# A change to a kernel

A Trainium2 kernel in raw Bass. Each change is traced through the code before it is run; then its result is given, and at the end why.

## The inputs

From the reference program:

~~~python
D_MODEL = 1024
BATCH = 1
SEQ = 512
DEPTH = 2
N_A = DEPTH // 2
N_B = DEPTH - N_A
N_HEADS = 16
HEAD_DIM = D_MODEL // N_HEADS
D_FF = 4 * D_MODEL
CONV_W = 3
Q_BLOCK = 128
N_MOD = 6
EPS = 1e-6
kernel_name = "yoco_shortconv_fox_adaln_trunk"
_drawn_inputs = setup_inputs
def setup_inputs(seed: int = 0) -> dict:
    key = jax.random.key(seed)
    ks = jax.random.split(key, 24)
    D, H, hd, FF = D_MODEL, N_HEADS, HEAD_DIM, D_FF
    nrm = lambda k, shape, s: jax.random.normal(k, shape, jnp.float32) * s
    gain = lambda k, shape: 1.0 + 0.05 * jax.random.normal(k, shape, jnp.float32)
    return {
        "x": nrm(ks[0], (BATCH, SEQ, D), 1.0),
        "c": nrm(ks[1], (BATCH, D), 1.0),
        "ada_w": nrm(ks[2], (DEPTH, D, N_MOD * D), 0.5 * D ** -0.5),
        "ada_b": nrm(ks[3], (DEPTH, N_MOD * D), 0.1),
        "norm_mix_g": gain(ks[4], (DEPTH, D)),
        "norm_mlp_g": gain(ks[5], (DEPTH, D)),
        "sc_w_in": nrm(ks[6], (N_A, D, 3 * D), D ** -0.5),
        "sc_conv": nrm(ks[7], (N_A, CONV_W, D), CONV_W ** -0.5),
        "sc_w_out": nrm(ks[8], (N_A, D, D), D ** -0.5),
        "kv_norm_g": gain(ks[9], (D,)),
        "w_kv": nrm(ks[10], (D, 2 * D), D ** -0.5),
        "k_norm_g": gain(ks[11], (hd,)),
        "w_f": nrm(ks[12], (D, H), 0.5 * D ** -0.5),
        "b_f": jax.random.uniform(ks[13], (H,), jnp.float32, 1.0, 6.0),
        "q_w": nrm(ks[14], (N_B, D, D), D ** -0.5),
        "q_norm_g": gain(ks[15], (N_B, hd)),
        "o_w": nrm(ks[16], (N_B, D, D), D ** -0.5),
        "mlp_w1": nrm(ks[17], (DEPTH, D, FF), D ** -0.5),
        "mlp_w2": nrm(ks[18], (DEPTH, FF, D), FF ** -0.5),
    }
def setup_inputs(seed=0):
    import zlib
    import numpy as np
    out = dict(_drawn_inputs(seed))
    spreads = {}
    factors = {'kv_norm_g': 8.0, 'k_norm_g': 8.0, 'w_f': 8.0, 'q_norm_g': 8.0}
    for name, (base, spread) in spreads.items():
        noise = np.random.default_rng([zlib.crc32(name.encode()), seed]).standard_normal(out[name].shape)
        drawn = base * np.exp(spread * noise) if base else spread * noise
        out[name] = __import__('jax').numpy.asarray(drawn.astype(out[name].dtype))
    for name, factor in factors.items():
        out[name] = (out[name] * factor).astype(out[name].dtype)
    return out
~~~

## The kernel

This version passes the check below. Parts that the changes do not touch are left out, as marked.

~~~python
from contextlib import ExitStack
import concourse.bass as bass
from concourse import mybir
F32 = mybir.dt.float32
F32R = mybir.dt.float32r
BF16 = mybir.dt.bfloat16
ALU = mybir.AluOpType
ACT = mybir.ActivationFunctionType
AX_X = mybir.AxisListType.X
P = 128
D = 1024
T = 512
KT = D // P
TT = T // P
FF = 4 * D
CH = FF // D
HEADS = 16
HD = D // HEADS
# ... lines 19 to 21 left out
MASKED = -1e30
WIN = 0
WOUT = WIN + 3 * KT
MLP0 = WOUT + KT
KVQ = MLP0 + 2 * CH * KT
OUT = KVQ + 3 * KT
MLP1 = OUT + KT
BLOCKS = MLP1 + 2 * CH * KT
GROUP = 4
QUARTERS = 4
X_BANK = [0, 1, 2, 3, 7, 7, 7, 7]
ADA_STEPS = [(0, 1, 2, 3, 4)] + 3 * [tuple(range(KT - 1))]
ADA_DIRECT = [tuple(k for k in range(KT) if k not in steps) for steps in ADA_STEPS]
STEP_NO = {(q, k): n for n, (q, k) in enumerate((q, k) for q in range(QUARTERS) for k in ADA_STEPS[q])}
DIRECT_NO = {(q, k): n for n, (q, k) in enumerate((q, k) for q in range(QUARTERS) for k in ADA_DIRECT[q])}
KVQ_ORDER = [("k", 0), ("v", 0), ("k", 1), ("q", 0), ("q", 1), ("v", 1)]
KVQ_ORDER += [(kind, j) for j in range(2, KT) for kind in "kqv"]
BLOCK_OF = {name: KVQ + n for n, name in enumerate(KVQ_ORDER)}
NORM_ORDER = [(kind, j) for j in range(KT) for kind in "kq"]
NORM_OF = {name: n for n, name in enumerate(NORM_ORDER)}
SQUARE_OF = {name: n for n, name in enumerate(name for name in KVQ_ORDER if name[0] != "v")}
KVQ_BANK = {(kind, j): 1 if kind == "k" else (0, 2)[(kind == "v") ^ j % 2] for kind, j in KVQ_ORDER}
KVQ_BANK["k", 1] = 7
MISC = 3
SUM_BANK = {name: MISC for name in KVQ_ORDER}
# ... lines 47 to 52 stand in the diff
P_COLS = P * TT * (TT + 1) // 2
LOGITS_AT = {0: (4, 0), 1: (4, 2 * P), 2: (5, 0), 3: (6, 0)}
Q_TILES = (3, 2, 1, 0)
PT_AT = {0: 1, 1: 5, 3: 8, 2: 9}
PT_BLOCKS = 11
def yoco_trunk(nc, x_in, c_in, ada_w, ada_b, norm_mix_g, norm_mlp_g, sc_w_in, sc_conv, sc_w_out,
               kv_norm_g, w_kv, k_norm_g, w_f, b_f, q_w, q_norm_g, o_w, mlp_w1, mlp_w2, out):
    top = [-(-nc.sbuf_base // 64) * 64]
    def at(name, shape, dt, offset):
        return nc.alloc_sbuf_tensor_at(name, shape, dt, offset=offset)
    def size(shape, dt):
        n = 2 if dt == BF16 else 4
        for s in shape[1:]:
            n *= s
        return -(-n // 64) * 64
    def new(name, shape, dt):
        offset = top[0]
        top[0] += size(shape, dt)
        return at(name, shape, dt, offset)
    def region(nbytes):
        offset = top[0]
        top[0] += nbytes
        return offset
    def stacked(offset, specs):
        made = []
        for name, shape, dt in specs:
            made.append(at(name, shape, dt, offset))
            offset += size(shape, dt)
        return made
    x = new("x", [P, KT, T], F32)
    act3 = [P, KT, T]
    region_h = region(2 * size(act3, F32))
    h_hi, h_lo = stacked(region_h, [("h_hi", act3, F32R), ("h_lo", act3, F32R)])
    region_g = region(2 * size(act3, F32))
    g_hi, g_lo = stacked(region_g, [("g_hi", act3, F32R), ("g_lo", act3, F32R)])
    ada_first, = stacked(region_g, [("ada_first", [P, 2, KT, 2, D // QUARTERS], F32)])
    out_lo, out_hi = stacked(region_g, [("out_lo", [P, GROUP, KT, P], F32R), ("out_hi", [P, GROUP, KT, P], F32R)])
    out_raw, = stacked(region_g, [("out_raw", [P, GROUP, KT, P], F32)])
    region_kv = region(4 * size(act3, F32))
    region_o = region_kv + 2 * size(act3, F32)
    (keys, queries, pt_hi, pt_lo, probs) = stacked(region_kv, [
        ("keys", [P, 2, 2, T], F32R), ("queries", [P, 2, 2, T], F32R),
        ("pt_hi", [P, PT_BLOCKS, P], F32R), ("pt_lo", [P, PT_BLOCKS, P], F32R),
        ("probs", [P, P_COLS], F32)])
    o_hi, o_lo = stacked(region_o, [("o_hi", act3, F32R), ("o_lo", act3, F32R)])
    z, ada_acc, ada_raw = stacked(region_kv, [
        ("z", [P, KT, T + CONV - 1], F32), ("ada_acc", [P, NMOD * D], F32),
        ("ada_raw", [P, 2, 2 * D], F32)])
    x_rows, = stacked(region_kv, [("x_rows", [P, TT, D], F32)])
    x_unit, = stacked(region_kv + size([P, KT, T + CONV - 1], F32) + size([P, NMOD * D], F32), [("x_unit", [P, TT, D], F32)])
    early_lo, = stacked(region_kv + size([P, KT, T + CONV - 1], F32) + size([P, NMOD * D], F32)
                        + size([P, TT, D], F32), [("early_lo", [P, KT, P], F32R)])
    y_rows, = stacked(region_kv, [("y_rows", [P, KT, TT, P], F32)])
    wf_hi, wf_lo, wf_raw, fg_u, fg_l, fg_f, fg_p = stacked(region_o, [
        ("wf_hi", [P, KT, P], F32R), ("wf_lo", [P, KT, P], F32R), ("wf_raw", [P, KT, HEADS], F32),
        ("fg_u", [HEADS, T], F32), ("fg_l", [HEADS, T], F32),
        ("fg_f", [HEADS, T], F32),
        ("fg_p", [HEADS, T], BF16)])
    f_parts, = stacked(region_o + 2 * size(act3, F32) - size([P, T], F32), [("f_parts", [96, T], F32R)])
    region_w = region(2 * size([P, GROUP, KT, P], F32))
    w_lo, w_hi = stacked(region_w, [("w_lo", [P, GROUP, KT, P], F32R), ("w_hi", [P, GROUP, KT, P], F32R)])
    raw, = stacked(region_w, [("raw", [P, GROUP, KT, P], F32)])
    rms = new("rms", [P, T], F32)
    ssum = new("ssum", [P, T], F32)
    region_qk = region(2 * size([P, 2, T], F32))
    ta, ty = stacked(region_qk, [("ta", [P, 2, T], F32), ("ty", [P, 2, T], F32)])
    qk, = stacked(region_qk, [("qk", [P, 2, 2, T], F32R)])
# ... lines 120 to 131 stand in the diff
    neg_f = new("neg_f", [96, T], BF16)
    rows_a = new("rows_a", [ROWS, P], F32)
    rows_b = new("rows_b", [2 * NMOD * KT, P], F32)
    cols = new("cols", [P, ROWS], F32)
    ada_bias = new("ada_bias", [P, 2 * NMOD * KT], F32)
    mod = new("mod", [P, 2 * NMOD * KT], F32)
    gains = new("gains", [P, 4, KT], F32)
    c_act = new("c_act", [P, KT], F32)
    c_tmp = new("c_tmp", [P, KT], F32)
    q_gain = new("q_gain", [P, 1], F32)
    k_gain = new("k_gain", [P, 1], F32)
    eps_col = new("eps_col", [P, 1], F32)
    tok = new("tok", [P, 4, TT], F32)
    bf_col = new("bf_col", [HEADS, 1], F32)
    neg_max = new("neg_max", [P, 2 * TT], F32)
    p_sum = new("p_sum", [P, 2 * TT], F32)
    p_inv = new("p_inv", [P, 2 * TT], F32)
    assert top[0] <= nc.sbuf_usable_end, top[0]
    def mcol(layer, part, j):
        k = (layer * NMOD + part) * KT
        return mod[:, k + j:k + j + 1] if isinstance(j, int) else mod[:, bass.ds(j + k, 1)]
    def hs_slot(j, cols):
        return (tc, ta)[j // 2 % 2][:, j % 2, cols]
    def tile3(t, j):
# ... lines 156 to 158 left out
    with ExitStack() as ctx:
        bank = [ctx.enter_context(nc.psum_tensor(f"bank{i}", [P, T], F32)) for i in range(8)]
        def sem(name):
            return ctx.enter_context(nc.semaphore(name))
# ... lines 163 to 171 left out
        consts = sem("consts")
# ... lines 173 to 190 left out
        unit_turned = sem("unit_turned")
        x_turned = sem("x_turned")
        x_ok = sem("x_ok")
        sq_ok = sem("sq_ok")
        half_done = sem("half_done")
        half_ok = sem("half_ok")
        sq_half = sem("sq_half")
        ss_ok = sem("ss_ok")
        norm_pe = sem("norm_pe")
        norm_y = sem("norm_y")
        norm_v = sem("norm_v")
        norm_ok = sem("norm_ok")
        hs_ok = sem("hs_ok")
        hh_ok = sem("hh_ok")
        h_ok = sem("h_ok")
        hi_ok = sem("hi_ok")
        lo_ok = sem("lo_ok")
        pe_done = sem("pe_done")
        bank_free = sem("bank_free")
        conv0 = sem("conv0")
        conv1 = sem("conv1")
        conv2 = sem("conv2")
        pad_ok = sem("pad_ok")
        g_hi_ok = sem("g_hi_ok")
# ... lines 215 to 220 stand in the diff
        normed = sem("normed")
        v_copied = sem("v_copied")
        k_hi_ok = sem("k_hi_ok")
        k_ok = sem("k_ok")
        v_turned = sem("v_turned")
        v_hi_ok = sem("v_hi_ok")
        v_ok = sem("v_ok")
        wf_hi_ok = sem("wf_hi_ok")
        wf_ok = sem("wf_ok")
        wf_zero = sem("wf_zero")
        fg_pe = sem("fg_pe")
        fg_act = sem("fg_act")
        fg_sum = sem("fg_sum")
        fg_ok = sem("fg_ok")
        pads_ok = sem("pads_ok")
        q_hi_ok = sem("q_hi_ok")
        q_ok = sem("q_ok")
        keys_in = [sem("keys_in0"), sem("keys_in1")]
        queries_in = [sem("queries_in0"), sem("queries_in1")]
        s_ok = sem("s_ok")
        max_ok = sem("max_ok")
        exp_ok = sem("exp_ok")
        p_ok = sem("p_ok")
        t_ok = sem("t_ok")
# ... lines 245 to 257 left out
        HALF = [slice(0, T // 2), slice(T // 2, T)]
        ALL = slice(0, T)
# ... lines 260 to 268 left out
        OWN = [slice(0, HD), slice(HD, P)]
        @block.sync
        def _(sp):
# ... lines 272 to 300 left out
            for half in range(2):
                sp.dma_start(rows_a[R_KN:R_KN + 1, half * HD:(half + 1) * HD],
                             k_norm_g.rearrange("(a n) -> a n", a=1)).then_inc(rows_more, 16)
                sp.dma_start(rows_a[R_QN:R_QN + 1, half * HD:(half + 1) * HD], q_norm_g).then_inc(rows_more, 16)
# ... lines 305 to 350 left out
            def head_keys(j, half):
                own, other, h = OWN[half], OWN[1 - half], 2 * j + half
# ... lines 353 to 355 left out
                copy(keys[own, :, half, :], qk[own, :, 1, :]).then_inc(keys_in[half], 16)
                copy(keys[other, 0, half, :], qk[own, 0, 1, :]).then_inc(keys_in[half], 16)
# ... lines 358 to 361 left out
            def head_queries(j, half):
                own, other, h = OWN[half], OWN[1 - half], 2 * j + half
# ... lines 364 to 366 left out
                copy(queries[own, :, half, :], qk[own, 0:1, 0, :].broadcast_to([HD, 2, T])).then_inc(queries_in[half], 16)
                copy(queries[other, 0, half, :], qk[own, 1, 0, :]).then_inc(queries_in[half], 16)
# ... lines 369 to 407 left out
                sp.dma_start(out[0].rearrange("(t p) d -> p t d", p=P)[:, :, j * P:(j + 1) * P],
                             y_rows[:, j, :, :]).then_inc(out_done, 16)
            sp.wait_ge(out_done, 16 * KT)
        @block.gpsimd
        def _(pool):
            steps = [0]
            def link(ins):
                steps[0] += 1
                ins.then_inc(pool_step, 1)
                pool.wait_ge(pool_step, steps[0])
            counted = {}
            def after(ins, signal):
                counted[signal.name] = counted.get(signal.name, 0) + 1
                ins.then_inc(signal, 1)
                pool.wait_ge(signal, counted[signal.name])
            def diagonal(t):
                link(pool.memset(t[:], 0.0))
                after(pool.affine_select(out=t[:], in_=t[:], compare_op=ALU.not_equal, fill=1.0, base=0,
                                         pattern=[[-1, P]], channel_multiplier=1), consts)
            diagonal(ident)
            after(pool.memset(eps_col[:], EPS), consts)
            after(pool.memset(ones[:], 1.0), consts)
            after(pool.memset(ada_acc[:, 2 * D:], 0.0), acc_zero)
            diagonal(ident_b)
            link(pool.memset(mask_b[:], 0.0))
            after(pool.affine_select(out=mask_b[:], in_=mask_b[:], compare_op=ALU.is_ge, fill=MASKED,
                                     base=0, pattern=[[-1, P]], channel_multiplier=1), consts)
            link(pool.memset(ones_head[:], 0.0))
            for half in range(2):
                own = slice(half * HD, (half + 1) * HD)
                after(pool.memset(ones_head[own, own], 1.0 / HD), consts)
            after(pool.memset(neg_f[:], 0.0), consts)
            for two in range(NMOD // 2):
                pool.wait_ge(ada_turned, 4 * two + 4)
                after(pool.memset(ada_acc[:, two * 2 * D:(two + 1) * 2 * D], 0.0), acc_zero)
            pool.wait_ge(ada_turned, ADA_ALL)
            pool.dma_start(wf_raw[:], w_f.rearrange("(k p) h -> p k h", p=P)).then_inc(wf_loaded, 16)
            after(pool.memset(wf_hi[:].bitcast(F32), 0.0), wf_zero)
            after(pool.memset(wf_lo[:].bitcast(F32), 0.0), wf_zero)
            for half in range(2):
                other, one = OWN[1 - half], OWN[1 - half].start
                after(pool.memset(keys[other, 1, half, :].bitcast(F32), 0.0), pads_ok)
                link(pool.memset(queries[other, 1, half, :].bitcast(F32), 0.0))
                after(pool.memset(queries[one:one + 3, 1, half, :].bitcast(F32), 1.0), pads_ok)
            after(pool.memset(pt_hi[:, 0, :].bitcast(F32), 0.0), pads_ok)
            after(pool.memset(pt_lo[:, 0, :].bitcast(F32), 0.0), pads_ok)
            f = fg_f[:]
            pool.wait_ge(fg_sum, 1)
            link(pool.tensor_copy(neg_f[0:HEADS, :], f))
            link(pool.tensor_tensor(fg_u[:], f, neg_f[0:HEADS, :], ALU.subtract))
            link(pool.tensor_copy(neg_f[32:32 + HEADS, :], fg_u[:]))
            link(pool.tensor_copy(fg_p[:], fg_u[:]))
            link(pool.tensor_tensor(neg_f[64:64 + HEADS, :], fg_u[:], fg_p[:], ALU.subtract))
            pool.tensor_copy(f_parts[:], neg_f[:]).then_inc(fg_ok, 1)
        @block.tensor
        def _(pe):
            mm, turn = nc.tensor.matmul, nc.tensor.transpose
            def products(out, weights_hi, weights_lo, hi, lo, k, cols=ALL):
                mm(out[:, cols], weights_hi, hi[:, k, cols], start=(k == 0), stop=False)
                mm(out[:, cols], weights_hi, lo[:, k, cols], start=False, stop=False)
                return mm(out[:, cols], weights_lo, hi[:, k, cols], start=False, stop=(k == KT - 1))
# ... lines 469 to 492 left out
            def norm_sum(n, half):
                out, cols = bank[4][:, 0:T // 2], HALF[half]
# ... lines 495 to 497 left out
                mm(out, ones[:], ssum[:, cols], start=True, stop=False)
                pe.wait_ge(sq_half, norm_no(n, half))
                mm(out, ones[:], tb[:, 1 - half, cols], start=False, stop=True).then_inc(norm_pe, 1)
# ... lines 501 to 549 left out
            pe.wait_ge(consts, C_ONES)
# ... lines 551 to 564 left out
            def quarter_direct(q):
                if q:
                    pe.wait_ge(ada_red, q)
                for k in ADA_DIRECT[q]:
                    pe.wait_ge(ada_in[q % 2][k], 16 * (q // 2 + 1))
                    for n in range(4):
                        one = mm(bank[6][:, n:n + 1], ada_first[:, q % 2, k, n // 2, n % 2 * P:(n % 2 + 1) * P],
# ... lines 572 to 574 left out
            def quarter_sum(q):
                pe.wait_ge(ada_stepped, STEP_NO[q, ADA_STEPS[q][-1]] + 1)
                for n in range(4):
                    c = n // 2 * KT + 2 * q + n % 2
                    one = mm(bank[6][:, n:n + 1], ada_acc[:, c * P:(c + 1) * P], ones[:, 0:1], start=False,
# ... lines 580 to 678 left out
                ready = down_ready(CH - 1)
                for j in range(KT if final else KT - SPLIT):
                    if not final and j % GROUP == 0:
                        at_group = ADA_L1 + 4 * (j // GROUP + 1)
                        ada_turn(at_group, at_group + 4)
                    dense(g + 4 * (CH - 1) + 2 + j // GROUP, j % GROUP, g_hi, g_lo, ready if j == 0 else None,
                          y_turn(j - 1) if final and j else None)
            def y_turn(j):
                def go():
                    pe.wait_ge(bank_free, BLOCKS - KT + j + 1)
                    if j >= 2:
                        pe.wait_ge(y_ok, j - 1)
                    for t in range(TT):
                        v = turn(bank[4 + j % 2][:, t * P:(t + 1) * P], x[:, j, t * P:(t + 1) * P], ident[:])
                    v.then_inc(y_turned, 1)
                return go
            mlp(MLP0, H_MLP0, G_MLP0, 1, False)
            pe.wait_ge(ada_red, ADA_ALL)
            last_blocks(KVQ - 1, g_hi, g_lo, 2)
            EARLY, LATE = range(0, KT // 2), range(KT // 2, KT)
            def kvq(kind, j, tiles, ready=None, cols=ALL):
                b = BLOCK_OF[kind, j]
                hi, lo = (g_hi, g_lo) if kind == "q" else (h_hi, h_lo)
                last = part_of(b, b % GROUP, bank[KVQ_BANK[kind, j]], hi, lo, tiles, ready, cols)
# ... lines 703 to 711 stand in the diff
                    v = turn(bank[MISC][:, t * P:(t + 1) * P], tb[:, 0, t * P:(t + 1) * P], ident[:])
                v.then_inc(v_turned, 1)
            def logits(h):
                half = h % 2
                if h:
                    pe.wait_ge(pt_ok, 3 * h)
                for qt in Q_TILES:
                    at_bank, c0 = LOGITS_AT[qt]
                    c0 += qt * P
                    mm(bank[at_bank][:, c0:c0 + P], ident_b[:], mask_b[:], start=(qt > 0), stop=False,
                       skip_group_check=True)
                pe.wait_ge(keys_in[half], 16 * KEY_MOVES * (h // 2 + 1))
                pe.wait_ge(queries_in[half], 16 * QUERY_MOVES * (h // 2 + 1))
                for qt in Q_TILES:
                    n = max((qt + 1) * P, 2 * P)
                    q_cols = slice(qt * P, (qt + 1) * P)
                    at_bank, c0 = LOGITS_AT[qt]
                    o = bank[at_bank][:, c0:c0 + n]
                    mm(o, queries[:, 0, half, q_cols], keys[:, 0, half, 0:n], start=False, stop=False, skip_group_check=True)
                    mm(o, queries[:, 1, half, q_cols], keys[:, 1, half, 0:n], start=False, stop=True,
                       skip_group_check=True).then_inc(s_ok, 1)
            def turn_probs(h):
                pe.wait_ge(p_ok, h + 1)
                for i, tiles in enumerate(((0,), (1, 3), (2,))):
# ... lines 736 to 742 left out
            def output(h):
# ... lines 744 to 752 left out
                def add(kt, t, start=False, stop=False):
                    return mm(bank[7][:, min(kt, 2) * P:T], v_parts[:, kt, first:first + 2, :], prob_t(t, kt),
# ... lines 755 to 761 left out
            pe.wait_ge(consts, C_NEG_F)
# ... lines 763 to 773 left out
            pe.wait_ge(hn_read, NORM_OF["k", 0] + 1)
# ... lines 775 to 782 left out
            pe.wait_ge(normed, NORM_OF["q", 0] + 1)
            kvq("v", 1, range(0, 3))
            pe.wait_ge(hn_read, NORM_OF["k", 1] + 1)
# ... lines 786 to 797 left out
            pe.wait_ge(normed, NORM_OF["k", 1] + 1)
# ... lines 799 to 804 left out
            pe.wait_ge(hn_read, NORM_OF["q", 1] + 1)
            head_sum("k", 2)
            kvq("q", 2, range(5, 6))
            for i in range(1, KT - 1):
# ... lines 809 to 812 left out
                pe.wait_ge(normed, NORM_OF["q", i] + 1)
                kvq("v", nxt, range(0, 3))
                pe.wait_ge(hn_read, NORM_OF["k", nxt] + 1)
# ... lines 816 to 823 left out
                pe.wait_ge(normed, NORM_OF["k", nxt] + 1)
# ... lines 825 to 829 left out
                pe.wait_ge(hn_read, NORM_OF["q", nxt] + 1)
# ... lines 831 to 873 left out
        def _(act):
            steps = [0]
            go = nc.scalar.activation
            def link(ins):
                steps[0] += 1
                ins.then_inc(act_step, 1)
                act.wait_ge(act_step, steps[0])
            def split(g, jj, beside=0):
                g, jj = g + jj // GROUP, jj % GROUP
                act.wait_ge(raw_in[jj], 16 * g + (16 - 16 * beside))
                go(w_hi[:, jj, :, :], raw[:, jj, :, :], ACT.Copy).then_inc(hi_ok, 1)
            def split_out(s):
                act.wait_ge(out_raw_in[s], 16)
                go(out_hi[:, s, :, :], out_raw[:, s, :, :], ACT.Copy).then_inc(hi_ok, 1)
# ... lines 888 to 895 left out
            def square_tile(m, j, s):
                if not isinstance(m, int) or m >= 2:
                    act.wait_ge(ss_ok, m - 1)
                go(tb[:, s, :], tile3(x, j), ACT.Square).then_inc(sq_ok, 1)
            def norm_root(n, half, cols):
                act.wait_ge(norm_pe, norm_no(n, half))
                sums = bank[4][:, 0:cols.stop - cols.start]
                link(go(ty[:, 0, cols], sums, ACT.Ln, bias=eps_col[:], scale=1.0 / D))
                go(ty[:, 0, cols], ty[:, 0, cols], ACT.Exp, scale=-0.5).then_inc(norm_y, 1)
                go(tc[:, 0, cols], sums, ACT.Identity, bias=eps_col[:], scale=1.0 / D).then_inc(norm_v, 1)
            def h_tile(m, j, hi, shift, cols=ALL):
                act.wait_ge(hs_ok, m + 1)
                if shift is None:
                    go(hi[:, j, cols], hs_slot(j, cols), ACT.Copy).then_inc(hh_ok, 1)
                else:
                    go(hi[:, j, cols], hs_slot(j, cols), ACT.Identity, bias=shift).then_inc(hh_ok, 1)
            def half_square(n, half, i, b):
# ... lines 913 to 920 left out
                go(tb[:, s, HALF[half]], x[:, j, HALF[half]], ACT.Square).then_inc(sq_ok if i < SPLIT - 1 else sq_half, 1)
# ... lines 922 to 948 left out
            act.wait_ge(consts, C_EPS)
            act.wait_ge(ms_ok, TT)
            link(go(tok[:, 1, :], tok[:, 0, :], ACT.Ln, bias=eps_col[:], scale=1.0 / D))
            go(tok[:, 1, :], tok[:, 1, :], ACT.Exp, scale=-0.5).then_inc(norm_y, 1)
            act.wait_ge(inv_ok, 1)
            for t in range(2, TT):
                go(x_unit[:, t, :], x_rows[:, t, :], ACT.Copy, scale=tok[:, 3, t:t + 1]).then_inc(unit_rest_ok, 1)
            def first_tile(j):
# ... lines 957 to 963 left out
                go(h_hi[:, j, :], hs_slot(j, ALL), ACT.Copy).then_inc(hh_ok, 1)
            def x_tile(j):
                act.wait_ge(x_turned, j + 1)
                go(x[:, j, :], bank[X_BANK[j]][:], ACT.Copy).then_inc(x_ok, 1)
            def split_early():
                act.wait_ge(raw_in[0], 32)
                go(early_hi[:], early_raw[:], ACT.Copy).then_inc(hi_ok, 1)
# ... lines 971 to 990 left out
            def step_cg(g, jj, j):
                act.wait_ge(pe_done, 4 * g + jj + 1)
                go(z[:, bass.ds(j, 1), CONV - 1:] if not isinstance(j, int) else z[:, j:j + 1, CONV - 1:],
                   bank[jj][:].rearrange("p (a t) -> p a t", a=1), ACT.Copy).then_inc(bank_free, 1)
# ... lines 995 to 998 left out
            def step_bg(g, jj, j):
                act.wait_ge(bank_free, 4 * g + jj - 1)
                z_t = z[:, bass.ds(j, 1), CONV - 1:] if not isinstance(j, int) else z[:, j:j + 1, CONV - 1:]
                go(ta[:, jj % 2, :].rearrange("p (a t) -> p a t", a=1), z_t, ACT.Copy,
                   scale=col(cols, j + (R_CONV + 2 * KT))).then_inc(conv0, 1)
                act.wait_ge(bank_free, 4 * g + jj + 1)
                go(tile3(g_hi, j), tb[:, jj % 2, :], ACT.Copy).then_inc(g_hi_ok, 1)
# ... lines 1006 to 1018 left out
            def into_stream(first, n):
                for j in range(KT - SPLIT):
                    if first != OUT:
                        after = lambda g, jj: split(g, jj + 3)
                    else:
                        after = (lambda g, jj: split_out(jj + 2)) if j < 2 else None
                    step_proj(SQ[n], after)(first // GROUP + j // GROUP, j % GROUP, j)
# ... lines 1026 to 1030 left out
                if n == 2:
                    act.wait_ge(wf_loaded, 16)
                    act.wait_ge(wf_zero, 2)
                    go(wf_hi[:, :, 0:HEADS], wf_raw[:], ACT.Copy).then_inc(wf_hi_ok, 1)
# ... lines 1035 to 1037 left out
            def mlp(first, g_base, final):
# ... lines 1039 to 1055 left out
                def y_tile(j):
                    act.wait_ge(y_turned, j + 1)
                    go(y_rows[:, j, :, :], bank[4 + j % 2][:].rearrange("p (t f) -> p t f", f=P),
                       ACT.Copy).then_inc(y_ok, 1)
# ... lines 1060 to 1063 left out
                c = CH - 1
                groups(4 * c + g0, 2, step_up(c))
                act.wait_ge(g_ok, g_base + KT * CH)
                if final:
                    groups(4 * c + g0 + 2, 2, step_final, True)
                    y_tile(KT - 1)
                else:
                    into_stream(first + (2 * CH - 1) * KT, 2)
            mlp(MLP0, G_MLP0, False)
            norm_in_halves(2, KVQ - 1, H_KV, lambda j: None)
            def forget_gate():
                act.wait_ge(fg_pe, 1)
                go(fg_u[:], bank[0][0:HEADS, :], ACT.Identity, bias=bf_col[:]).then_inc(fg_act, 1)
                link(go(fg_l[:], bank[0][0:HEADS, :], ACT.Abs, bias=bf_col[:]))
                link(go(fg_l[:], fg_l[:], ACT.Exp, scale=-1.0))
                go(fg_l[:], fg_l[:], ACT.Ln, bias=ones[0:HEADS, 0:1]).then_inc(fg_act, 1)
            def after_block(kind, j):
                b = BLOCK_OF[kind, j] + 3
                split(b // GROUP, b % GROUP)
            def head_square(kind, j):
                act.wait_ge(pe_done, BLOCK_OF[kind, j] + 1)
                if (kind, j) == ("q", 0):
                    act.wait_ge(v_turned, 1)
                elif (kind, j) == ("k", 1):
                    act.wait_ge(hn_pe, NORM_OF["k", 0] + 1)
# ... lines 1089 to 1094 stand in the diff
                act.wait_ge(hn_pe, NORM_OF[kind, j] + 1)
                if j:
                    moves, moved = (QUERY_MOVES, queries_in) if kind == "q" else (KEY_MOVES, keys_in)
                    for half in range(2):
                        act.wait_ge(moved[half], 16 * moves * j)
                half_y2, y = root_of(kind)
                link(go(y, bank[SUM_BANK[kind, j]][:], ACT.Ln, bias=eps_col[:]))
                link(go(y, y, ACT.Exp, scale=-0.5))
                go(half_y2, y, ACT.Square, scale=0.5 ** 0.5).then_inc(hn_y, 1)
            def high(kind, j):
                act.wait_ge(normed, NORM_OF[kind, j] + 1)
                n = "qk".index(kind)
                go(qk[:, 0, n, :], ty[:, n, :], ACT.Copy).then_inc(k_hi_ok if n else q_hi_ok, 1)
            def v_copy(j):
                act.wait_ge(pe_done, BLOCK_OF["v", j] + 1)
                if j == 1:
                    act.wait_ge(hn_pe, NORM_OF["q", 0] + 1)
                if j:
                    act.wait_ge(v_turned, j)
                go(tb[:, 0, :], bank[KVQ_BANK["v", j]][:], ACT.Copy).then_inc(v_copied, 1)
            def v_high(j):
                act.wait_ge(v_turned, j + 1)
                if j:
                    act.wait_ge(pv_ok, 2 * j)
                go(v_parts[:, :, 0::3, :], bank[MISC][:].rearrange("p (t a f) -> p t a f", a=2, f=HD),
                   ACT.Copy).then_inc(v_hi_ok, 1)
            def exponentials(h, first=0, last=TT):
                for i, qt in list(enumerate(Q_TILES))[first:last]:
# ... lines 1123 to 1131 left out
            def probs_high(h):
                for i in range(3):
# ... lines 1134 to 1137 left out
                    go(pt_hi[:, first:first + n, :],
                       bank[4 + i][:, 0:n * P].rearrange("p (b c) -> p b c", c=P),
                       ACT.Copy).then_inc(pt_hi_ok, 1)
            def out_high(h):
                own, other = OWN[h % 2], OWN[1 - h % 2]
# ... lines 1143 to 1145 left out
                go(o_hi[own, h // 2, :], bank[7][own, :], ACT.Copy).then_inc(o_hi_ok, 1)
                go(rms[own, :], bank[7][other, :], ACT.Copy).then_inc(o_rest_ok, 1)
# ... lines 1148 to 1223 left out
        def _(dve):
            steps = [0]
            tt, stt, ts = nc.vector.tensor_tensor, nc.vector.scalar_tensor_tensor, nc.vector.tensor_scalar
            def link(ins):
                steps[0] += 1
                ins.then_inc(vec_step, 1)
                dve.wait_ge(vec_step, steps[0])
            def split(g, jj):
                g, jj = g + jj // GROUP, jj % GROUP
                dve.wait_ge(hi_ok, 4 * g + jj + 1)
                tt(w_lo[:, jj, :, :], raw[:, jj, :, :], w_hi[:, jj, :, :], ALU.subtract).then_inc(lo_ok, 1)
            def split_out(s):
                dve.wait_ge(hi_ok, OUT + GROUP + s + 1)
                tt(out_lo[:, s, :, :], out_raw[:, s, :, :], out_hi[:, s, :, :], ALU.subtract).then_inc(lo_ok, 1)
# ... lines 1238 to 1245 left out
            def add_square(m, s):
                dve.wait_ge(sq_ok, m + 1)
                dve.wait_ge(ss_ok, m)
                tt(ssum[:], ssum[:], tb[:, s, :], ALU.add).then_inc(ss_ok, 1)
            def refine_start(dst, y):
                link(stt(out=dst, in0=y, scalar=-0.5, in1=y, op0=ALU.mult, op1=ALU.mult))
            def refine_end(dst, v, y):
                link(tt(dst, dst, v, ALU.mult))
                link(stt(out=dst, in0=dst, scalar=1.5, in1=y, op0=ALU.add, op1=ALU.mult))
# ... lines 1255 to 1264 left out
            def h_low(m, j, shift, hi, lo, cols=ALL):
                dve.wait_ge(hh_ok, m + 1)
                if shift is None:
                    tt(lo[:, j, cols], hs_slot(j, cols), hi[:, j, cols], ALU.subtract).then_inc(h_ok, 1)
                else:
                    stt(out=lo[:, j, cols], in0=hs_slot(j, cols), scalar=shift(j), in1=hi[:, j, cols],
                        op0=ALU.add, op1=ALU.subtract).then_inc(h_ok, 1)
# ... lines 1272 to 1288 left out
            def half_add(n, half, i):
# ... lines 1290 to 1293 left out
                tt(ssum[:, cols], ssum[:, cols], tb[:, (i + 1 + half) % 2, cols], ALU.add).then_inc(ss_ok, 1)
# ... lines 1295 to 1315 left out
            def ada_reduce(first, last):
# ... lines 1317 to 1322 left out
                for n in range(first, last):
                    part = slice(4 * ADA_ORDER[n], 4 * ADA_ORDER[n] + 4)
                    done = tt(mod[:, part], mod[:, part], ada_bias[:, part], ALU.add)
                link(done)
# ... lines 1327 to 1342 left out
            def quarter_gain(q):
                both = lambda t: t[:, 0:2 * KT].rearrange("p (a b) -> p a b", a=2)[:, :, 2 * q:2 * q + 2]
                dve.wait_ge(ada_turned, q + 1)
                tt(both(mod), bank[6][:, 0:4].rearrange("p (a b) -> p a b", a=2), both(ada_bias),
# ... lines 1347 to 1351 left out
            def split_early():
                dve.wait_ge(hi_ok, GROUP + 1)
                tt(early_lo[:], early_raw[:], early_hi[:], ALU.subtract).then_inc(lo_ok, 1)
# ... lines 1355 to 1360 left out
            link(ts(c_tmp[:], c_tmp[:], 1.0, None, ALU.add))
            link(nc.vector.reciprocal(c_tmp[:], c_tmp[:]))
            tt(c_act[:], cols[:, R_C:R_C + KT], c_tmp[:], ALU.mult).then_inc(c_ok, 1)
# ... lines 1364 to 1367 left out
            link(stt(out=half_y2, in0=y, scalar=-0.5, in1=y, op0=ALU.mult, op1=ALU.mult))
            ts(total, total, 1.0 / D, EPS, ALU.mult, ALU.add).then_inc(norm_v, 1)
            dve.wait_ge(norm_v, 1)
            link(tt(half_y2, half_y2, total, ALU.mult))
# ... lines 1372 to 1408 left out
            link(ts(q_gain[:], cols[:, R_QN:R_QN + 1], -HD ** -0.5, None, ALU.mult))
            link(ts(k_gain[:], cols[:, R_KN:R_KN + 1], -1.0, None, ALU.mult))
# ... lines 1411 to 1413 left out
            link(nc.vector.memset(z[:, :, 0:CONV - 1], 0.0))
# ... lines 1415 to 1428 left out
            def step_xv(g, jj, j):
# ... lines 1430 to 1433 left out
                tt(z_t, bank[jj][:].rearrange("p (a t) -> p a t", a=1), z_t, ALU.mult).then_inc(bank_free, 1)
                split(g, jj + 3)
            def step_bg(g, jj, j):
# ... lines 1437 to 1439 left out
                stt(out=acc, in0=z[:, bass.ds(j, 1), 1:T + 1], scalar=col(cols, j + (R_CONV + KT)), in1=acc,
                    op0=ALU.mult, op1=ALU.add).then_inc(conv1, 1)
                dve.wait_ge(conv1, j + 1)
                stt(out=acc, in0=z[:, bass.ds(j, 1), 0:T], scalar=col(cols, j + R_CONV), in1=acc,
# ... lines 1444 to 1446 left out
                tt(tb[:, s, :], bank[jj][:], ta[:, s, :], ALU.mult).then_inc(bank_free, 1)
# ... lines 1448 to 1450 left out
                tt(tile3(g_lo, j), tb[:, s, :], tile3(g_hi, j), ALU.subtract).then_inc(g_ok, 1)
# ... lines 1452 to 1469 left out
            link(nc.vector.memset(ssum[:], 0.0))
            def into_stream(first, n, layer, part, before_second_group=None):
                for j in range(KT - SPLIT):
                    after = next_split
                    if first == OUT:
                        after = (lambda g, jj: split_out(jj + 2)) if j < 2 else None
                    elif j == GROUP - 1:
                        after = lambda g, jj: (before_second_group(), next_split(g, jj))
                    step_proj(layer, part, SQ[n], after)(first // GROUP + j // GROUP, j % GROUP, j)
# ... lines 1479 to 1490 left out
                if n == 2:
                    dve.wait_ge(wf_hi_ok, 1)
                    tt(wf_lo[:, :, 0:HEADS], wf_raw[:], wf_hi[:, :, 0:HEADS], ALU.subtract).then_inc(wf_ok, 1)
# ... lines 1494 to 1499 left out
            def mlp(layer, first, g_base, final):
                def step_up(c, ada):
                    def step(g, jj, j):
                        s = jj % 2
                        dve.wait_ge(bank_free, 4 * g + jj + 1)
                        tt(tb[:, s, :], ta[:, s, :], ta[:, s, :], ALU.mult).then_inc(g_a, 1)
                        dve.wait_ge(g_a, KT * c + j + (g_base - KT + 1))
                        dve.wait_ge(g_hi_ok, KT * c + j + (g_base + 1))
                        tt(tile3(g_lo, j), tb[:, s, :], tile3(g_hi, j), ALU.subtract).then_inc(g_ok, 1)
# ... lines 1509 to 1537 left out
                ada_reduce(ADA_L1, ADA_L1 + 4)
                gain(2, 1, 1, R_MIX + KT, M_MIX1)
                link(nc.vector.memset(ssum[:], 0.0))
                groups(4 * c + g0 + 1, 1, step_up(c, False), j0=GROUP)
                ada_reduce(ADA_L1 + 4, ADA_L1 + 8)
                def rest():
                    ada_reduce(ADA_L1 + 8, ADA_ALL)
                    gain(3, 1, 4, R_MLP + KT, M_MLP1)
                into_stream(first + (2 * CH - 1) * KT, 2, layer, 5, rest)
            mlp(0, MLP0, G_MLP0, False)
            norm_in_halves(2, KVQ - 1, H_KV, 0, 5, lambda j: cols[:, R_KV + j:R_KV + j + 1], None)
            def after_block(kind, j):
                b = BLOCK_OF[kind, j] + 3
                split(b // GROUP, b % GROUP)
            def root_of(kind):
                return (tc[:, 0, :], ty[:, 0, :]) if kind == "q" else (tv[:], ty[:, 1, :])
            def head_norm(kind, j):
                half_y2, y = root_of(kind)
                n = NORM_OF[kind, j]
                dve.wait_ge(hn_y, n + 1)
                if n:
                    dve.wait_ge(normed, n)
                stt(out=ssum[:], in0=bank[SUM_BANK[kind, j]][:], scalar=EPS, in1=half_y2, op0=ALU.add,
                    op1=ALU.mult).then_inc(hn_read, 1)
                dve.wait_ge(hn_read, n + 1)
# ... lines 1563 to 1568 stand in the diff
                tt(qk[:, 1, n, :], ty[:, n, :], qk[:, 0, n, :], ALU.subtract).then_inc(k_ok if n else q_ok, 1)
            def v_low(j):
                dve.wait_ge(v_hi_ok, j + 1)
                tt(v_parts[:, :, 1:3, :], bank[MISC][:].rearrange("p (t a f) -> p t a f", a=2, f=HD),
                   v_parts[:, :, 0::3, :], ALU.subtract).then_inc(v_ok, 1)
            def maxima(h):
                for i, qt in enumerate(Q_TILES):
                    s = TT * (h % 2) + i
                    at_bank, c0 = LOGITS_AT[qt]
                    dve.wait_ge(s_ok, TT * h + (i + 1 if i < 2 else TT))
                    if h >= 2 and i == 0:
                        dve.wait_ge(exp_ok, TT * (h - 1))
                    nc.vector.tensor_reduce(neg_max[:, s:s + 1], bank[at_bank][:, c0:c0 + (qt + 1) * P], AX_X,
                                            ALU.max, negate=True).then_inc(max_ok, 1)
            def normalize(h):
                for first in (0, 2):
                    slots = slice(TT * (h % 2) + first, TT * (h % 2) + first + 2)
                    dve.wait_ge(exp_ok, TT * h + first + 2)
                    link(nc.vector.reciprocal(p_inv[:, slots], p_sum[:, slots]))
                    for i in range(first, first + 2):
                        qt = Q_TILES[i]
                        p = probs[:, P_OFF[qt]:P_OFF[qt] + (qt + 1) * P]
                        s = TT * (h % 2) + i
                        one = ts(p, p, p_inv[:, s:s + 1], None, ALU.mult)
                one.then_inc(p_ok, 1)
            def probs_low(h):
                for i in range(3):
                    dve.wait_ge(pt_hi_ok, 3 * h + i + 1)
                    first, n = ((1, 4), (5, 4), (9, 2))[i]
                    tt(pt_lo[:, first:first + n, :],
                       bank[4 + i][:, 0:n * P].rearrange("p (b c) -> p b c", c=P),
                       pt_hi[:, first:first + n, :], ALU.subtract).then_inc(pt_ok, 1)
            def out_low(h):
                own = OWN[h % 2]
                dve.wait_ge(o_hi_ok, h + 1)
                tt(o_lo[own, h // 2, :], bank[7][own, :], o_hi[own, h // 2, :], ALU.subtract).then_inc(o_own_ok, 1)
                dve.wait_ge(o_rest_ok, h + 1)
                dve.wait_ge(o_own_ok, h + 1)
                tt(o_lo[own, h // 2, :], o_lo[own, h // 2, :], rms[own, :], ALU.add).then_inc(o_ok, 1)
            make_h(H_Q, 2, lambda j: mcol(1, 0, j), g_hi, g_lo, 0, KT // 2)
            after_block("k", 0)
            make_h(H_Q, 2, lambda j: mcol(1, 0, j), g_hi, g_lo, KT // 2, KT)
            dve.wait_ge(fg_act, 2)
            link(ts(fg_u[:], fg_u[:], 0.0, None, ALU.min))
            nc.vector.tensor_tensor_scan(fg_f[:], fg_l[:], fg_u[:], 0.0, ALU.add, ALU.subtract).then_inc(fg_sum, 1)
            head_norm("k", 0)
            after_block("v", 0)
            low("k", 0)
            v_low(0)
            head_norm("q", 0)
            low("q", 0)
# ... lines 1620 to 1625 stand in the diff
            head_norm("q", 1)
            low("k", 1)
            probs_low(0)
            after_block("v", 1)
            low("q", 1)
# ... lines 1631 to 1636 stand in the diff
                nxt = i + 1
                maxima(2 * i)
# ... lines 1639 to 1644 stand in the diff
                after_block("q", nxt)
                head_norm("q", nxt)
                maxima(2 * i + 1)
# ... lines 1648 to 1653 stand in the diff
                    after_block("k", nxt + 1)
            maxima(HEADS - 2)
            normalize(HEADS - 2)
            split(OUT // GROUP, 3)
            out_low(HEADS - 3)
            v_low(KT - 1)
            probs_low(HEADS - 2)
            split_out(0)
            maxima(HEADS - 1)
            normalize(HEADS - 1)
            out_low(HEADS - 2)
            probs_low(HEADS - 1)
            split_out(1)
            out_low(HEADS - 1)
            dve.wait_ge(normed, 2 * KT)
            dve.wait_ge(v_copied, KT)
            nc.vector.memset(ssum[:], 0.0).then_inc(bank_free, OUT - KVQ)
            dve.wait_ge(bank_free, OUT)
            into_stream(OUT, 3, 1, 2)
            norm_in_halves(3, OUT + KT - 1, H_MLP1, 1, 2, lambda j: gains[:, 3, j:j + 1], lambda j: mcol(1, 3, j))
            mlp(1, MLP1, G_MLP1, True)
_INS = ["x", "c", "ada_w", "ada_b", "norm_mix_g", "norm_mlp_g", "sc_w_in", "sc_conv", "sc_w_out",
        "kv_norm_g", "w_kv", "k_norm_g", "w_f", "b_f", "q_w", "q_norm_g", "o_w", "mlp_w1", "mlp_w2"]
def kernel(**inputs):
# ... lines 1678 to 1690 left out
~~~

## The check

Each version is built for the chip and then run in the instruction-level simulator with its race detector on. The run must end, and the outputs must be finite and agree with the reference within bounds. A version can fail by a data race, a semaphore race, a deadlock, NaN or inf, wrong values, a read of memory that it has not written, or a refusal by the build. The simulator fills memory that was never written with NaN and refuses most reads of bytes that still belong to an earlier tile. The race detector takes semaphore waits and drains, with what follows from them, as order. Queue order serves between TensorE's matmuls and transposes, except in the row-tile case below; on another engine it does not order a compute instruction's write after an earlier compute instruction's read, whatever the distance. It also counts as data races, when nothing orders them, two engines on one PSUM bank and 32-partition quadrant, reads included; two matmuls from different row tiles of one tiling mode into one bank and quadrant; and two Pool instructions in which different Q7 cores both read or both write the same 16 partitions, the cores being counted from each operand's start partition. A wait on an engine's compute instruction covers its earlier compute instructions. Most reads of SBUF or PSUM bytes last written under another tensor's name are refused, padding included.

## Change 1, to the kernel above

~~~diff
--- before.py
+++ after.py
@@ -47,6 +47,8 @@
 SUM_BANK["q", 0] = 5
 SUM_BANK.update({("q", j): 7 for j in range(2, KT)})
 SQUARE_SLOT = {name: 0 if name == ("q", 0) else 1 for name in KVQ_ORDER}
+WHOLE_SQUARES = (("k", 0), ("q", 0), ("k", 1))
+PARTS_OF = {name: n for n, name in enumerate(name for name in NORM_ORDER if name not in WHOLE_SQUARES)}
 R_C, R_MIX, R_MLP, R_CONV, R_KV, R_KN, R_QN = 0, 8, 24, 40, 64, 72, 73
 ROWS = 74
 P_OFF = [P * (qt * (qt + 1) // 2) for qt in range(TT)]
@@ -120,12 +122,17 @@
     early_hi, = stacked(region_qk + size([P, 2, T], F32), [("early_hi", [P, KT, P], F32R)])
     region_tb = region(size([P, 2, T], F32))
     tb, = stacked(region_tb, [("tb", [P, 2, T], F32)])
+    sq_lo, = stacked(region_tb + size([P, T], F32), [("sq_lo", [P, T], F32R)])
     early_raw, = stacked(region_tb, [("early_raw", [P, KT, P], F32)])
-    tc = new("tc", [P, 2, T], F32)
+    region_tc = region(size([P, 2, T], F32))
+    tc, = stacked(region_tc, [("tc", [P, 2, T], F32)])
+    sq_hi, = stacked(region_tc + size([P, T], F32), [("sq_hi", [P, T], F32R)])
     tv = new("tv", [P, T], F32)
     ident = new("ident", [P, P], F32)
     ones = new("ones", [P, P], F32)
-    ones_head = new("ones_head", [P, P], F32)
+    region_ones = region(size([P, P], F32))
+    ones_head, = stacked(region_ones, [("ones_head", [P, P], F32)])
+    ones_head_r, = stacked(region_ones, [("ones_head_r", [P, P], F32R)])
     ident_b = new("ident_b", [P, P], BF16)
     mask_b = new("mask_b", [P, P], BF16)
     v_parts = new("v_parts", [P, TT, 4, HD], F32R)
@@ -215,6 +222,8 @@
         g_a = sem("g_a")
         g_ok = sem("g_ok")
         hn_sq = sem("hn_sq")
+        hn_hi = sem("hn_hi")
+        hn_lo = sem("hn_lo")
         hn_pe = sem("hn_pe")
         hn_y = sem("hn_y")
         hn_read = sem("hn_read")
@@ -703,9 +712,15 @@
                 if tiles[-1] == KT - 1:
                     last.then_inc(pe_done, 1)
             def head_sum(kind, j):
-                pe.wait_ge(hn_sq, SQUARE_OF[kind, j] + 1)
-                mm(bank[SUM_BANK[kind, j]][:], ones_head[:], tb[:, SQUARE_SLOT[kind, j], :], start=True,
-                   stop=True).then_inc(hn_pe, 1)
+                out = bank[SUM_BANK[kind, j]][:]
+                if (kind, j) in WHOLE_SQUARES:
+                    pe.wait_ge(hn_sq, SQUARE_OF[kind, j] + 1)
+                    mm(out, ones_head[:], tb[:, SQUARE_SLOT[kind, j], :], start=True, stop=True).then_inc(hn_pe, 1)
+                else:
+                    pe.wait_ge(hn_hi, PARTS_OF[kind, j] + 1)
+                    mm(out, ones_head_r[:], sq_hi[:], start=True, stop=False)
+                    pe.wait_ge(hn_lo, PARTS_OF[kind, j] + 1)
+                    mm(out, ones_head_r[:], sq_lo[:], start=False, stop=True).then_inc(hn_pe, 1)
             def v_turn(j):
                 pe.wait_ge(v_copied, j + 1)
                 for t in range(TT):
@@ -1089,6 +1104,10 @@
                 elif j:
                     act.wait_ge(hn_pe, NORM_OF[kind, j])
                 go(tb[:, SQUARE_SLOT[kind, j], :], bank[KVQ_BANK[kind, j]][:], ACT.Square).then_inc(hn_sq, 1)
+                if (kind, j) not in WHOLE_SQUARES:
+                    act.wait_ge(hn_sq, SQUARE_OF[kind, j] + 1)
+                    act.wait_ge(hn_pe, NORM_OF[kind, j])
+                    go(sq_hi[:], tb[:, SQUARE_SLOT[kind, j], :], ACT.Copy).then_inc(hn_hi, 1)
             def root_of(kind):
                 return (tc[:, 0, :], ty[:, 0, :]) if kind == "q" else (tv[:], ty[:, 1, :])
             def head_root(kind, j):
@@ -1563,6 +1582,9 @@
                 link(stt(out=ssum[:], in0=ssum[:], scalar=1.5, in1=y, op0=ALU.subtract, op1=ALU.mult))
                 stt(out=y, in0=bank[KVQ_BANK[kind, j]][:], scalar=q_gain[:] if kind == "q" else k_gain[:],
                     in1=ssum[:], op0=ALU.mult, op1=ALU.mult).then_inc(normed, 1)
+            def square_low(kind, j):
+                dve.wait_ge(hn_hi, PARTS_OF[kind, j] + 1)
+                tt(sq_lo[:], tb[:, 1, :], sq_hi[:], ALU.subtract).then_inc(hn_lo, 1)
             def low(kind, j):
                 n = "qk".index(kind)
                 dve.wait_ge(k_hi_ok if n else q_hi_ok, j + 1)
@@ -1620,6 +1642,7 @@
             after_block("k", 1)
             after_block("q", 0)
             head_norm("k", 1)
+            square_low("q", 1)
             after_block("q", 1)
             maxima(0)
             normalize(0)
@@ -1631,6 +1654,7 @@
             maxima(1)
             normalize(1)
             out_low(0)
+            square_low("k", 2)
             probs_low(1)
             after_block("k", 2)
             for i in range(1, KT - 1):
@@ -1639,6 +1663,7 @@
                 head_norm("k", nxt)
                 normalize(2 * i)
                 out_low(2 * i - 1)
+                square_low("q", nxt)
                 low("k", nxt)
                 v_low(i)
                 probs_low(2 * i)
@@ -1648,6 +1673,8 @@
                 low("q", nxt)
                 normalize(2 * i + 1)
                 out_low(2 * i)
+                if nxt < KT - 1:
+                    square_low("k", nxt + 1)
                 probs_low(2 * i + 1)
                 after_block("v", nxt)
                 if nxt < KT - 1:
~~~

### Trace

1. Hunks in order.
 - Constants: `WHOLE_SQUARES` = k0, q0, k1; `PARTS_OF` numbers the other NORM_ORDER names: q1 = 0, k2 = 1, q2 = 2, … q7 = 12.
 - SBUF: `sq_lo` at region_tb + 2048 B, `sq_hi` at region_tc + 2048 B, and `ones_head_r` (F32R) at the same offset as `ones_head` (F32).
 - Semaphores: `hn_hi` and `hn_lo`.
 - PE `head_sum`: one fp32 matmul for the whole names, two F32R matmuls for the rest.
 - ACT `head_square`: a Copy into `sq_hi`.
 - DVE: `square_low`, called for q1, k2, then q(nxt), and k(nxt+1) when nxt < 7.

2. Space. `tb`, `tc` and `ones_head` keep their sizes (4096, 4096, 512 B), and the new names overlay them, so `top` does not grow. Two semaphores are added; the full list is partly left out, but the printed names are below the 256 on the core, of which some are reserved.

3. Counts. `square_low` runs for q1, k2 and then, for i = 1..6 (nxt = 2..7), q2..q7 and k3..k7. That gives 2 + 6 + 5 = 13. `PARTS_OF` has 16 − 3 = 13 names. Its order q1, k2, q2, k3, …, k7, q7 matches the DVE call order. First trip: `hn_hi` ≥ 1, then `hn_lo` becomes 1. Middle, q4: PARTS_OF = 6, so both waits are for 7. Last, q7: wait for 13. The counts agree.

4. Is `tb[:, 1, :]` safe beside `sq_lo`? The offset region_tb + 2048 is exactly `tb[:, 1, :]`. DVE's `tt(sq_lo[:], tb[:, 1, :], sq_hi[:], ALU.subtract)` therefore writes over its own input, element on element, both fp32-sized with the same pattern. ACT's Copy has read the slot earlier, and `hn_hi` covers that read. The next square is another ACT write under `tb`. It follows `act.wait_ge(hn_pe, NORM_OF[kind, j])`, and that count arrives with the second matmul of the previous head, which itself waited for `hn_lo`. For q1 the previous head is k1, whose single matmul raises `hn_pe` to 3. The slot is ordered, and the next reader of `tb[:, 1, :]` follows a write under `tb`.

5. Is `sq_hi` over `tc[:, 1, :]` in conflict? `root_of` uses only `tc[:, 0, :]`. `hs_slot` uses `tc[:, 1, :]` at j = 1 and 5 in `make_h`. DVE ends both `make_h` calls before `head_norm("k", 0)`, whose `hn_read` PE waits for before going on to the k1 sum, and ACT's q1 copy waits for `hn_pe` ≥ 3. DVE's earlier reads are covered through that chain. For reuse, ACT waits for the previous `hn_pe`, which covers PE's read of `sq_hi`; PE's own wait on `hn_lo` before that covers DVE's read.

6. Do the two matmuls form a proper accumulation? `start=True, stop=False` and then `start=False, stop=True` write the same full bank columns. q1 uses bank 3 and q(j≥2) bank 7, as the single matmul did. Between the two there is only a wait on the PE queue, so no other TensorE write can fall between them. Numerically, 1/64 is a power of two and the high and low parts restore the square closely. F32R in both operands matches the use in `products`.

7. Does the first new sum get its signals? ACT writes the q1 square once its earlier waits hold, then waits for its own `hn_sq` at SQUARE_OF + 1. KVQ order without v is k0, k1, q0, q1, so that is 4. The Copy raises `hn_hi` to 1. Inside `head_sum`, PE's first F32R matmul waits only for this. DVE's place for `square_low("q", 1)` is after `head_norm("k", 1)`, and q1's square needs nothing of DVE later than that among the printed lines. No cycle is visible ahead of this matmul. For k2, `square_low` sits behind `out_low(0)`, whose PE side (`output(0)`) is among lines left out; its place against `head_sum("k", 2)` cannot be settled, and it would come later than q1.

8. Who writes the bytes of `ones_head_r` under that name? Pool has `link(pool.memset(ones_head[:], 0.0))` and `after(pool.memset(ones_head[own, own], 1.0 / HD), consts)`. Both write through `ones_head`. The new name exists only in added lines: its allocation by `stacked(region_ones, …)` and the two reads `mm(out, ones_head_r[:], …)`. Left-out lines are unchanged by the diff and the name is new, so none of them can write it. The allocation is a second tensor at the same offset, not a view of the first.

9. Is such a cross-name read used elsewhere without harm? Other F32R tensors that are filled as fp32 use a bitcast of the same tensor: `wf_hi[:].bitcast(F32)`, `keys[other, 1, half, :].bitcast(F32)`, `pt_hi[:, 0, :].bitcast(F32)`. `raw` and `w_lo` share a region, but each is written under its own name before it is read. The check states that most reads of bytes last written under another tensor's name are refused. At `head_sum("q", 1)` the stationary operand is all 128 × 128 words of `ones_head_r`, every one last written as `ones_head`. The values in memory are right and the `consts` wait orders them, but the read is of another tensor's bytes. The Trainium skill does not say anything about this bookkeeping; it is the check's own rule.

10. Weighing. The overlays of steps 4 and 5 are ordered, and the counts match. The cross-name read in step 9 depends on no timing and is met at the first split sum, q1, in the attention prologue. The unresolved k2 order could only matter after it. The forecast is a refused read of `ones_head_r`, whose bytes still belong to `ones_head`.

Verdict before the run: it reads memory that it has not written, or goes out of bounds (chance of passing: 4 in 100).

### Result

The version read memory that it had not written, or went out of bounds.

~~~text
RuntimeError: Attempt to read data for sbuf tensor ones_head_r_98 (id: 55) accessed memory that's potentially conflicting with
  - ones_head_97 (line 64, 
~~~

## Trying a fix

Steps 8 and 9 found it: the message's `ones_head_r_98` (id 55) is the added overlay, and `ones_head_97` (line 64, where the text is cut) owns the bytes. The repair must read those words as F32R under the name that Pool wrote, through a bitcast.

~~~diff
--- before.py
+++ after.py
@@ -131,7 +131,5 @@
     ident = new("ident", [P, P], F32)
     ones = new("ones", [P, P], F32)
-    region_ones = region(size([P, P], F32))
-    ones_head, = stacked(region_ones, [("ones_head", [P, P], F32)])
-    ones_head_r, = stacked(region_ones, [("ones_head_r", [P, P], F32R)])
+    ones_head = new("ones_head", [P, P], F32)
     ident_b = new("ident_b", [P, P], BF16)
     mask_b = new("mask_b", [P, P], BF16)
@@ -719,7 +717,7 @@
                 else:
                     pe.wait_ge(hn_hi, PARTS_OF[kind, j] + 1)
-                    mm(out, ones_head_r[:], sq_hi[:], start=True, stop=False)
+                    mm(out, ones_head[:].bitcast(F32R), sq_hi[:], start=True, stop=False)
                     pe.wait_ge(hn_lo, PARTS_OF[kind, j] + 1)
-                    mm(out, ones_head_r[:], sq_lo[:], start=False, stop=True).then_inc(hn_pe, 1)
+                    mm(out, ones_head[:].bitcast(F32R), sq_lo[:], start=False, stop=True).then_inc(hn_pe, 1)
             def v_turn(j):
                 pe.wait_ge(v_copied, j + 1)
~~~

Both split matmuls now read `ones_head`, the tensor that Pool filled, so the refusal has no object. Zero and 1/64 are exact at any precision, and space and counts stay as they were. The `sq_hi` and `sq_lo` overlays are written under their own names before each read. Risks remain: the printed bitcasts all go from F32R to F32, and the order of `square_low("k", 2)` behind `out_low(0)` against left-out PE lines may hide a deadlock. Chance of passing: 82 in 100.

The patched version passed the check.

The pass confirms that the `ones_head` bitcast removes the refusal and that no race or deadlock follows; no chip ran the patched version. The memory layout, bytes and instructions stay as they were, so it quiets the check only, and gives up nothing of the change but the second name. "The repair must read" is too narrow: an F32R tensor written through `.bitcast(F32)`, as with `wf_hi`, also keeps one name. The forecast's deadlock risk was a guess at left-out PE lines.

## Why change 1 failed

The deciding rule is the check's own: most reads of bytes last written under another tensor's name are refused, however well they are ordered, and the matmul's read of `ones_head_r` is one of them. Before the change only `ones_head` existed, written and read under one name. The bytes and values were right throughout: 1/64 in the two diagonal blocks and 0 elsewhere, in 4-byte words. The printed code thus points to an objection of the checker only; a chip was not run.

The trace in hindsight. Step 8 decided it by asking who writes the bytes, and step 9 applied the name rule. The recount agrees with step 3: 13 `square_low` calls for 13 entries of `PARTS_OF`, with q4 at 6. The first run stopped at this read, so it leaves the k2 order of step 7 open. The pass of the patched version, which keeps the overlays of `sq_lo` and `sq_hi`, the counts and the order of `out_low(0)` before `square_low("k", 2)`, closes steps 4 to 7 for the check. Step 7 had left the k2 order open because `output` is among the left-out lines; no deadlock came of it.

To carry over. When a change gives bytes a second tensor name at the same offset, check for each read under which name those bytes were last written. Where only the dtype is to change, a bitcast of one tensor keeps writer and reader under the same name.
